# A change to a kernel

A Trainium2 kernel in Tile. Each change is traced through the code before it is run; then its result is given, and at the end why.

## The inputs

From the reference program:

~~~python
D_MODEL = 1024
BATCH = 1
SEQ = 256
DEPTH = 1
EPS = 1e-6
D_RNN = D_MODEL
RNN_BLOCKS = 8
RNN_BW = D_RNN // RNN_BLOCKS
CONV_W = 4
LRU_C = 8.0
N_HEADS = 8
HEAD_DIM = 128
D_ATT = N_HEADS * HEAD_DIM
MOBA_BLOCK = 256
MOBA_TOPK = 3
Q_CHUNK = 16
ROPE_DIMS = HEAD_DIM // 4
ROPE_THETA = 500000.0
N_BRANCH = 2
D_BRANCH = D_MODEL
D_IN = 2 * D_RNN + 3 * D_ATT + N_BRANCH * D_MODEL
N_EXPERTS = 32
TOP_K = 4
D_FF = D_MODEL
SWIGLU_LIMIT = 7.0
SWIGLU_ALPHA = 1.702
EXPERT_ROWS = 256
kernel_name = 'hybrid_rglru_moba_moe_adaln'
_drawn_inputs = setup_inputs
def setup_inputs(seed: int = 0) -> dict:
    key = jax.random.key(seed)
    ks = jax.random.split(key, 32)
    f32 = jnp.float32
    L = DEPTH
    def nrm(k, shape, scale):
        return jax.random.normal(k, shape, f32) * scale
    u = jax.random.uniform(ks[13], (L, D_RNN), f32, 0.9, 0.999)
    a0 = u ** (1.0 / LRU_C)
    return {
        'x': nrm(ks[0], (BATCH, SEQ, D_MODEL), 1.0),
        'c': nrm(ks[1], (BATCH, D_MODEL), 1.0),
        'positions': jnp.tile(jnp.arange(SEQ, dtype=jnp.int32)[None, :], (BATCH, 1)),
        'ada_w': nrm(ks[2], (L, D_MODEL, 6 * D_MODEL), 0.5 * D_MODEL ** -0.5),
        'ada_b': nrm(ks[3], (L, 6 * D_MODEL), 0.01),
        'norm1_g': 1.0 + nrm(ks[4], (L, D_MODEL), 0.02),
        'norm2_g': 1.0 + nrm(ks[5], (L, D_MODEL), 0.02),
        'w_in': nrm(ks[6], (L, D_MODEL, D_IN), D_MODEL ** -0.5),
        'conv_w': nrm(ks[7], (L, CONV_W, D_RNN), CONV_W ** -0.5),
        'conv_b': nrm(ks[8], (L, D_RNN), 0.01),
        'w_rg_a': nrm(ks[9], (L, RNN_BLOCKS, RNN_BW, RNN_BW), RNN_BW ** -0.5),
        'b_rg_a': nrm(ks[10], (L, D_RNN), 0.01),
        'w_rg_x': nrm(ks[11], (L, RNN_BLOCKS, RNN_BW, RNN_BW), RNN_BW ** -0.5),
        'b_rg_x': nrm(ks[12], (L, D_RNN), 0.01),
        'lru_lambda': jnp.log(a0) - jnp.log1p(-a0),
        'q_norm_g': 1.0 + nrm(ks[14], (L, HEAD_DIM), 0.02),
        'k_norm_g': 1.0 + nrm(ks[15], (L, HEAD_DIM), 0.02),
        'b_gate': nrm(ks[16], (L, N_BRANCH, D_MODEL), 0.01),
        'w_branch': nrm(ks[17], (L, N_BRANCH, D_BRANCH, D_MODEL), D_BRANCH ** -0.5),
        'w_out': nrm(ks[18], (L, D_MODEL, D_MODEL), D_MODEL ** -0.5),
        'w_router': nrm(ks[19], (L, D_MODEL, N_EXPERTS), D_MODEL ** -0.5),
        'b_router': nrm(ks[20], (L, N_EXPERTS), 0.01),
        'w_up': nrm(ks[21], (L, N_EXPERTS, D_MODEL, 2 * D_FF), D_MODEL ** -0.5),
        'b_up': nrm(ks[22], (L, N_EXPERTS, 2 * D_FF), 0.01),
        'w_down': nrm(ks[23], (L, N_EXPERTS, D_FF, D_MODEL), D_FF ** -0.5),
        'b_down': nrm(ks[24], (L, N_EXPERTS, D_MODEL), 0.01),
    }
def setup_inputs(seed=0):
    import zlib
    import numpy as np
    out = dict(_drawn_inputs(seed))
    spreads = {}
    factors = {'ada_b': 3.302,
     'norm1_g': 8.0,
     'norm2_g': 13.838,
     'conv_b': 5.976,
     'b_rg_a': 46.395,
     'b_rg_x': 40.402,
     'q_norm_g': 8.0,
     'k_norm_g': 8.0,
     'b_gate': 35.416,
     'b_router': 33.352,
     'b_up': 55.957,
     'b_down': 200.0}
    for name, (base, spread) in spreads.items():
        noise = np.random.default_rng([zlib.crc32(name.encode()), seed]).standard_normal(out[name].shape)
        drawn = base * np.exp(spread * noise) if base else spread * noise
        out[name] = __import__('jax').numpy.asarray(drawn.astype(out[name].dtype))
    for name, factor in factors.items():
        out[name] = (out[name] * factor).astype(out[name].dtype)
    return out
~~~

## The kernel

This version passes the check below. Parts that the changes do not touch are left out, as marked.

~~~python
from contextlib import ExitStack
import concourse.bass as bass
import concourse.tile as tile
from concourse import mybir
F32 = mybir.dt.float32
F32R = mybir.dt.float32r
BF16 = mybir.dt.bfloat16
I32 = mybir.dt.int32
AF = mybir.ActivationFunctionType
ALU = mybir.AluOpType
AX = mybir.AxisListType
ET = mybir.EngineType
PSUM = bass.MemoryType.PSUM
P = 128
D = 1024
S = 256
NT = S // P
KB = D // P
NH = 8
# ... lines 20 to 24 left out
NEG = -1e30
RING_A = 3
SM = {}
_o = 0
for _n, _w in (("c", 8), ("n1", 8), ("n2", 8), ("adab", 32), ("convw", 32), ("convb", 8),
               ("brga", 8), ("brgx", 8), ("lam", 8), ("bgate", 16)):
    SM[_n] = (_o, _o + _w)
    _o += _w
SMW = _o
RV = {}
_o = 0
for _n, _w in (("qg", 128), ("kg", 128), ("brouter", 32), ("freq", 16)):
    RV[_n] = (_o, _o + _w)
    _o += _w
RVW = _o
class Timed:
    RATE = {"act": (0.10, 0.00083), "dve": (0.07, 0.00104), "pool": (0.12, 0.0023), "pe": (0.0, 0.000427)}
    def __init__(self, engine, clock, name):
        self.engine, self.clock, self.name = engine, clock, name
    def __getattr__(self, op):
        f = getattr(self.engine, op)
# ... lines 46 to 56 stand in the diff
            return f(*args, **kw)
        return call
def body(ctx, tc, x, smalls, rowv, pos, ada, w_in, w_rg, w_br, w_out, w_router, adab,
         w_up, b_up, w_down, b_down, out, dump=None):
    nc = tc.nc
    clock = {"pe": 0.0, "act": 0.0, "dve": 0.0, "pool": 0.0}
    V, A = Timed(nc.vector, clock, "dve"), Timed(nc.scalar, clock, "act")
    G, T = Timed(nc.gpsimd, clock, "pool"), Timed(nc.tensor, clock, "pe")
# ... lines 65 to 74 stand in the diff
    sm = const.tile([P, SMW], F32, name="sm")
    nc.sync.dma_start(sm, smalls)
    x_sb = const.tile([P, NT, D], F32, name="x_sb")
    for t in range(NT):
        nc.sync.dma_start(x_sb[:, t, :], x[t * P:(t + 1) * P, :])
    rv = const.tile([P, RVW], F32, name="rv")
    def smc(n, i=None):
        a, b = SM[n]
        return sm[:, a:b] if i is None else sm[:, a + i:a + i + 1]
    def col(w, n):
        return const.tile([P, w], F32, name=n)
    jp = const.tile([P, P], F32, name="jp")
    G.iota(jp, pattern=[[1, P]], base=0, channel_multiplier=-1, allow_small_or_imprecise_dtypes=True)
    ident = const.tile([P, P], F32, name="ident")
    V.tensor_scalar(ident, jp, 0.0, None, op0=ALU.is_equal)
    mhalf = const.tile([P, 16], F32, name="mhalf")
    V.memset(mhalf, -0.5)
    def rsqrt_mean(out_, ss, n):
        w = out_.shape[-1]
        V.tensor_scalar(out_, ss, 1.0 / n, EPS, op0=ALU.mult, op1=ALU.add)
        G.tensor_tensor(out_, out_, mhalf[:, :w], op=ALU.pow)
    silc = col(8, "silc")
    A.activation(silc, smc("c"), AF.Tanh, scale=0.5)
    V.scalar_tensor_tensor(silc, silc, 1.0, smc("c"), op0=ALU.add, op1=ALU.mult)
    silb = const.tile([P, KB, 32], F32, name="silb")
    V.tensor_scalar(silb, silc.unsqueeze(2).to_broadcast([P, KB, 32]), 0.5, None, op0=ALU.mult)
    fl, f1, f2, fa, fps = ExitStack(), ExitStack(), ExitStack(), ExitStack(), ExitStack()
    frL = fl.enter_context(tc.tile_pool(name="frL", bufs=1))
    fr1 = f1.enter_context(tc.tile_pool(name="fr1", bufs=1, side="right"))
    early = fa.enter_context(tc.tile_pool(name="early", bufs=2, side="right"))
    psf = fps.enter_context(tc.tile_pool(name="psf", bufs=2, space=PSUM))
    def w4(name, shape=None, dt=F32):
        return frL.tile(shape or [P, 1024], dt, tag="w4", name=name, bufs=6)
    def w2(name, shape, dt=F32):
        return frL.tile(shape, dt, tag="w2", name=name, bufs=8)
    def mm_ps():
        return psf.tile([P, 4, 256], F32, tag="mm", name="mm", bufs=2)
    def tp_ps():
        return psf.tile([P, 512], F32, tag="tp", name="tp", bufs=2)
    def rg_ps():
        return psf.tile([P, 512], F32, tag="rg", name="rg", bufs=2)
# ... lines 116 to 126 stand in the diff
    at = [0]
    def prefetch(n=1):
        for _ in range(n):
# ... lines 130 to 136 stand in the diff
    nc.sync.dma_start(rv, bass.AP(tensor=rowv.tensor, offset=rowv.offset, ap=[[0, P], [1, RVW]]))
    for g in range(2):
        nc.sync.dma_start(wrg[g], w_rg[g])
    r1 = col(NT, "r1")
    ss1 = col(NT, "ss1")
    xh = [w4(f"xh{t}") for t in range(NT)]
    xhT = [w4("xhT", [P, 4, S]) for h in range(2)]
    for t in range(NT):
        A.activation(xh[t], x_sb[:, t, :], AF.Square, accum_out=ss1[:, t:t + 1])
        rsqrt_mean(r1[:, t:t + 1], ss1[:, t:t + 1], D)
        V.tensor_scalar(xh[t], x_sb[:, t, :], r1[:, t:t + 1], None, op0=ALU.mult)
        for h in range(2):
            tp = tp_ps()
            for j in range(4):
                k = 4 * h + j
                T.transpose(tp[:, j * P:(j + 1) * P], xh[t][:, k * P:(k + 1) * P], ident)
# ... lines 153 to 173 stand in the diff
        c = 2 * (i % 4)
        V.scalar_tensor_tensor(A_[:, c:c + 2], m[:, 2:4], 1.0, smc(gn)[:, c:c + 2], op0=ALU.add, op1=ALU.mult)
    def shift(part, k):
        c = 16 * part + 4 * (k // 2) + k % 2
        return mods[:, c:c + 1]
    h1h = fr1.tile([P, KB, S], F32R, name="h1h")
    h1l = fr1.tile([P, KB, S], F32R, name="h1l")
    h1 = [(h1h[:, k, :], h1l[:, k, :]) for k in range(KB)]
    def make_h1(k):
        hk = w2("hk", [P, S])
        A.activation(hk, xhT[k // 4][:, k % 4, :], AF.Identity, scale=A1[:, k:k + 1], bias=shift(0, k))
        V.tensor_copy(h1[k][0], hk)
        V.tensor_tensor(h1[k][1], hk, h1[k][0].bitcast(F32), op=ALU.subtract)
    def split(piece):
        hi = frL.tile([P, 512], F32R, tag="whi", name="whi", bufs=3)
        lo = frL.tile([P, 512], F32R, tag="wlo", name="wlo", bufs=3)
        acopy(hi, piece)
        V.tensor_tensor(lo, piece, hi.bitcast(F32), op=ALU.subtract)
        return hi, lo
    def tstep(ps, w, hl, k):
        (hi, lo), (wh, wl) = hl, w
        for b in range(4):
            c = slice(b * P, (b + 1) * P)
            first = k == 0 and b % 2 == 0
            T.matmul(ps[:, b, :], wh[:, c], hi, start=first, stop=False, skip_group_check=True)
            T.matmul(ps[:, b, :], wh[:, c], lo, start=False, stop=False, skip_group_check=True)
            T.matmul(ps[:, b, :], wl[:, c], hi, start=False, stop=k == KB - 1, skip_group_check=True)
    def rstep(ps, w, hl, k):
        (hi, lo), (wh, wl) = hl, w
        for t in range(NT):
            c = slice(t * P, (t + 1) * P)
            T.matmul(ps[:, t, :], hi[:, c], wh, start=k == 0, stop=False)
            T.matmul(ps[:, t, :], hi[:, c], wl, start=False, stop=False)
            T.matmul(ps[:, t, :], lo[:, c], wh, start=False, stop=k == KB - 1)
    side = []
    step = [0]
    def spawn(gen, lag=0, front=False):
        side.insert(0 if front else len(side), [gen, step[0] + lag])
    def run_one(ent):
        try:
            lag = next(ent[0])
        except StopIteration:
            side.remove(ent)
            return True
        if lag == "E":
            side.remove(ent)
            side.append(ent)
        ent[1] = step[0] + (lag if isinstance(lag, int) else 1)
        return lag != "W"
    def pump(force=0):
        for ent in list(side):
            late = max(clock["act"], clock["dve"]) - clock["pe"]
            if late > SLACK and force <= 0:
                break
# ... lines 228 to 233 stand in the diff
    def require(*evs):
        while not all(ev in ready for ev in evs):
            assert side, evs
            step[0] += 1
            pump(2)
    def drain():
        while side:
            step[0] += 1
            pump(9)
    LA = 2
    SLACK = 1.0
    class Group:
        def __init__(self, key, kind, hl, ks=range(KB), end=None, ps=None, last=True, need=None, pre=None):
            self.need, self.pre = need or (lambda k: ()), pre or (lambda k: ())
            self.key, self.kind, self.hl, self.ks, self.end, self.ps, self.last = key, kind, hl, list(ks), end, ps, last
    def run_groups(groups):
        steps = [(g, k) for g in groups for k in g.ks]
        ws = {}
        def emit_split(i):
            if i < len(steps):
                g, k = steps[i]
                require(*g.pre(k))
                gr_ = grans[g.key]
                ws[i] = split(gr_[:, k * 512:(k + 1) * 512])
                if g.last and k == g.ks[-1]:
                    grans.pop(g.key)
                    prefetch()
        m = min(clock.values())
        for c in clock:
            clock[c] = m
        for i in range(LA):
            emit_split(i)
        for i, (g, k) in enumerate(steps):
            emit_split(i + LA)
            if k == g.ks[0]:
                if g.ps is None:
                    g.ps = mm_ps()
                g.v = g.ps if g.kind == "t" else g.ps.rearrange("p (t a) b -> p t (a b)", t=NT)
            require(*g.need(k))
            hl = g.hl(k) if callable(g.hl) else g.hl[k]
            (tstep if g.kind == "t" else rstep)(g.v, ws.pop(i), hl, k)
            step[0] += 1
# ... lines 276 to 284 stand in the diff
    px0, px1 = mm_ps(), mm_ps()
    X0, X1 = ("i", 0), ("i", 1)
    identb = const.tile([P, P], BF16, name="identb")
    maskb = const.tile([P, P], BF16, name="maskb")
    trib = const.tile([P, P], BF16, name="trib")
    onesb = const.tile([P, P], BF16, name="onesb")
    sel = const.tile([96, NE], BF16, name="sel")
    iota = const.tile([P, CAP], F32, name="iota")
    rsel = const.tile([P, P], F32, name="rsel")
    ang = const.tile([P, NT, HALF], F32, name="ang")
    posf = col(NT, "posf")
    cos2 = const.tile([P, NT, 2, HALF], F32, name="cos2")
    sin2 = const.tile([P, NT, 2, HALF], F32, name="sin2")
    rr = const.tile([P, 2, NT, HALF], F32, name="rr")
    kk = const.tile([P, NT, HALF], F32, name="kk")
    sp2, spm4 = col(8, "sp2"), col(8, "spm4")
    t0, t1, t2 = col(8, "t0"), col(8, "t1"), col(8, "t2")
    hba, hbx, hbg = col(8, "hba"), col(8, "hbx"), col(16, "hbg")
    def prep():
        fr = rv[:, RV["freq"][0]:RV["freq"][1]]
# ... lines 305 to 339 left out
            V.scalar_tensor_tensor(r_, kk, -C2, r_, op0=ALU.mult, op1=ALU.add)
            V.scalar_tensor_tensor(r_, kk, -C3, r_, op0=ALU.mult, op1=ALU.add)
            if i:
                V.tensor_scalar(r_, r_, 1.5707963267948966, None, op0=ALU.add)
            V.tensor_scalar(r_, r_, PI, -PI, op0=ALU.min, op1=ALU.max)
            yield
        for i, dst in enumerate((sin2, cos2)):
            A.activation(dst[:, :, 1, :], rr[:, i], AF.Sin)
            G.tensor_scalar(dst[:, :, 0, :], dst[:, :, 1, :], float(2 * i - 1), None, op0=ALU.mult)
        G.tensor_copy(identb, ident)
        V.tensor_scalar(maskb, jp, 0.0, NEG, op0=ALU.is_gt, op1=ALU.mult)
        V.tensor_scalar(trib, jp, 0.0, None, op0=ALU.is_gt)
        yield
        G.memset(onesb, 1.0)
        for i in range(3):
            G.tensor_copy(sel[32 * i:32 * i + 32, :], identb[32 * i:32 * i + 32, 32 * i:32 * i + 32])
        G.iota(iota, pattern=[[1, CAP]], base=0, channel_multiplier=0, allow_small_or_imprecise_dtypes=True)
        G.memset(rsel, 0.0)
        for q in range(4):
            G.memset(rsel[32 * q:32 * q + (1 if q else 2), :], 1.0)
# ... lines 360 to 376 stand in the diff
    fa.close()
    fr2 = f2.enter_context(tc.tile_pool(name="fr2", bufs=1, side="right", reuse_waits="tile"))
    def e4(name, shape=None, dt=F32):
        return fr2.tile(shape or [P, 1024], dt, tag="e4", name=name, bufs=4)
    hrnn = [fr2.tile([P, 4, S], F32, tag=f"yr{g}", name=f"hrnn{g}") for g in range(2)]
    yr = [None, None]
    v_sb = fr2.tile([P, NT, D], F32, name="v_sb")
    qT = frL.tile([P, NH, S], F32, tag="qT", name="qT")
    kT = frL.tile([P, NH, S], F32, tag="kT", name="kT")
    def rnn(g, ps):
        xr = w4("xr", [P, 4, S])
        acopy(xr[:, :2], ps[:, :2])
        V.tensor_copy(xr[:, 2:], ps[:, 2:])
        yield "E"
        xc = w4("xc", [P, 4, S])
        for b in range(4):
            n = 4 * g + b
            A.activation(xc[:, b, :], xr[:, b, :], AF.Identity, scale=smc("convw", n), bias=smc("convb", n))
            for i in range(1, 4):
                V.scalar_tensor_tensor(xc[:, b, i:], xr[:, b, :S - i], smc("convw", 8 * i + n), xc[:, b, i:],
                                       op0=ALU.mult, op1=ALU.add)
            yield
        thx = e4("thx", [P, 4, S])
        s_ = e4("s_", [P, 4, S])
# ... lines 401 to 412 stand in the diff
            yield
        V.scalar_tensor_tensor(a_, a_, 1.0, s_, op0=ALU.add, op1=ALU.mult)
        A.activation(s_, s_, AF.Sqrt)
        yield
        V.tensor_scalar(a_, a_, -1.0, 1.0, op0=ALU.mult, op1=ALU.add)
        yield
        V.scalar_tensor_tensor(thx, thx, 1.0, xc, op0=ALU.add, op1=ALU.mult)
        yield
        V.scalar_tensor_tensor(s_, a_, 1.0, s_, op0=ALU.add, op1=ALU.mult)
        V.memset(s_[:, :, 0:1], 1.0)
        yield
        V.scalar_tensor_tensor(thx, thx, 0.5, s_, op0=ALU.mult, op1=ALU.mult)
        yield
        for b in range(4):
            V.tensor_tensor_scan(hrnn[g][:, b, :], a_[:, b, :], thx[:, b, :], 0.0, op0=ALU.mult, op1=ALU.add)
            if b % 2:
                yield
        ready.add(("hrnn", g))
    def qk_norm(n, gname, dst, ps):
        rows = [w2("qrow", [P, 4, HD]) for t in range(NT)]
# ... lines 433 to 435 left out
            pv = ps[:, t, :].rearrange("p (h d) -> p h d", d=HD)
            V.tensor_copy(rows[t], pv)
            sq = w2("sq", [P, 4, HD])
            for j in range(4):
                A.activation(sq[:, j, :], pv[:, j, :], AF.Square, accum_out=ssq[:, t, j:j + 1])
            yield "E" if t else 1
        rsqrt_mean(rq.rearrange("p t h -> p (t h)"), ssq.rearrange("p t h -> p (t h)"), HD)
        yield 2
        gr_ = rv[:, RV[gname][0]:RV[gname][1]]
        for t in range(NT):
            V.tensor_tensor(rows[t], rows[t], rq[:, t, :].unsqueeze(2).to_broadcast([P, 4, HD]), op=ALU.mult)
            V.tensor_tensor(rows[t], rows[t], gr_.unsqueeze(1).to_broadcast([P, 4, HD]), op=ALU.mult)
            ro = w2("ro", [P, 2, 4, 2 * HALF])
            c2 = cos2[:, t].rearrange("p a b -> p (a b)").unsqueeze(1).to_broadcast([P, 4, 2 * HALF])
            G.tensor_tensor(ro[:, 0], rows[t][:, :, :2 * HALF], c2, op=ALU.mult)
            for hf in range(2):
                s2 = sin2[:, t, hf, :].unsqueeze(1).to_broadcast([P, 4, HALF])
                G.tensor_tensor(ro[:, 1, :, hf * HALF:(hf + 1) * HALF],
                                rows[t][:, :, (1 - hf) * HALF:(2 - hf) * HALF], s2, op=ALU.mult)
            G.tensor_tensor(rows[t][:, :, :2 * HALF], ro[:, 0], ro[:, 1], op=ALU.add)
# ... lines 456 to 464 stand in the diff
    def take_v(n, ps):
        ready.add(("v", n))
        for t in range(NT):
            (V.tensor_copy if t else acopy)(v_sb[:, t, 512 * n:512 * n + 512], ps[:, t, :])
        yield
    scale = HD ** -0.5
    ya = []
    def attend(hp):
        yield from wait(("qg", hp // 2), ("kg", hp // 2), ("v", hp // 2), "prep")
# ... lines 474 to 480 stand in the diff
            sm_ = frL.tile([P, 2], F32, tag="smx", name="smx", bufs=3)
            for i in range(2):
                h = 2 * hp + i
# ... lines 484 to 492 stand in the diff
            V.reciprocal(sm_, sm_)
            for i in range(2):
                V.tensor_scalar(pr[:, i, :L], pr[:, i, :L], sm_[:, i:i + 1], None, op0=ALU.mult)
# ... lines 496 to 515 stand in the diff
            ready.add(("ya", h))
            yield
    def gelu_mul(g, ps):
        gr_ = w4("gr", [P, 4, S])
        tt = w4("tt", [P, 4, S])
        acopy(gr_, ps)
        yield "E"
        A.activation(tt, gr_, AF.Square)
        yield
# ... lines 525 to 530 stand in the diff
        yield
        yield from wait(("hrnn", g))
        V.scalar_tensor_tensor(tt, tt, 0.5, hrnn[g], op0=ALU.mult, op1=ALU.mult)
        hi = fr2.tile([P, 4, S], F32R, tag=f"yr{g}", name=f"yrh{g}")
        lo = fr2.tile([P, 4, S], F32R, tag=f"yrl{g}", name=f"yrl{g}")
        yr[g] = (hi, lo)
        acopy(hi, tt)
        yield
        V.tensor_tensor(lo, tt, hi.bitcast(F32), op=ALU.subtract)
        ready.add(("yr", g))
        yield
    g_rows = {}
# ... lines 543 to 566 stand in the diff
        c = n // NE
        b0 = w2("b0", [P, 512])[:n]
        bp = frL.tile([P, 3, 512], BF16, tag="w4", name="bp", bufs=6)[:n]
        nc.gpsimd.dma_start(b0, src.rearrange("e (c j) -> (e c) j", j=512))
        yield 4
        for i in range(3):
            V.tensor_copy(bp[:, i, :], b0)
            if i < 2:
                V.tensor_tensor(b0, b0, bp[:, i, :], op=ALU.subtract)
            for j in range(c):
                nc.gpsimd.dma_start(dst[32 * i:32 * i + 32, j * 512:(j + 1) * 512], bp[j:n:c, i, :])
            yield
    wr = const.tile([P, KB, NE], F32, name="wr")
    crow = const.tile([P, NE], F32, name="crow")
    def router_prep():
        nc.gpsimd.dma_start(wr, w_router)
        yield from wait(*[("ada", i) for i in range(4, 8)])
        cb = w4("cb", [P, KB, P])
        yield
# ... lines 586 to 594 stand in the diff
        def run():
            for g in gens:
                yield from g
        return run()
    mix = {}
    m0 = [None, None]
    ths = {}
    def gates(br, g, ps):
        th = w4("gate", [P, 4, S])
        ths[br, g] = th
        for b in range(4):
            n = 8 * br + 4 * g + b
            A.activation(th[:, b, :], ps[:, b, :], AF.Tanh, scale=0.5, bias=hbg[:, n:n + 1])
            if b % 2:
                yield
        ready.add(("th", br, g))
    def zmul(br, g, pz):
        yield from wait(("th", br, g))
        th = ths[br, g]
        for h in range(2):
            c = slice(2 * h, 2 * h + 2)
            V.scalar_tensor_tensor(th[:, c], th[:, c], 1.0, pz[:, c], op0=ALU.add, op1=ALU.mult)
            if br == 0:
                m0[g] = th
                yield
                continue
            V.tensor_tensor(m0[g][:, c], m0[g][:, c], th[:, c], op=ALU.add)
            if not mix:
                mix["h"] = frL.tile([P, KB, S], F32R, tag="qT", name="mxh")
                mix["l"] = frL.tile([P, KB, S], F32R, tag="kT", name="mxl")
            o = slice(4 * g + 2 * h, 4 * g + 2 * h + 2)
            A.activation(mix["h"][:, o, :], m0[g][:, c], AF.Copy, scale=0.5)
            V.scalar_tensor_tensor(mix["l"][:, o, :], m0[g][:, c], 0.5, mix["h"][:, o, :].bitcast(F32),
                                   op0=ALU.mult, op1=ALU.subtract)
            ready.add(("mix", g, h))
            yield
    def scale_out(n):
        yield from wait(("g1b", n))
        gr_ = grans[("o", n)]
        for k in range(KB):
            c = slice(k * 512, (k + 1) * 512)
            G.tensor_tensor(gr_[:, c], gr_[:, c], g1b[:, n, :], op=ALU.mult)
# ... lines 637 to 667 stand in the diff
        def end(v):
            if (br, g) == (0, 0):
                spawn(bias3(bup, b_up, P))
            if (br, g) == (0, 1):
                spawn(bias3(bdn, b_down, 64))
                spawn(router_prep())
            if br == 1:
                spawn(scale_out(g), 2)
            return zmul(br, g, v)
        return end
    for br in range(2):
        for g in range(2):
            order += [Group(("i", 10 + 2 * br + g), "t", h1, end=lambda v, br=br, g=g: gates(br, g, v)),
                      Group(("b", 2 * br + g), "t", yparts(ya if br else yr), end=z_end(br, g),
                            need=(lambda k: [("ya", k)]) if br else (lambda k: [("yr", k // 4)]))]
    Y = x_sb
    ssn = const.tile([P, NT, 2], F32, name="ssn")
    r2 = col(NT, "r2")
    lg = const.tile([P, NT, NE], F32, name="lg")
    x1T = {}
# ... lines 688 to 700 stand in the diff
        A.activation(sq, Y[:, t, 512 * n:512 * n + 512], AF.Square, accum_out=ssn[:, t, n:n + 1])
    def wo_end(ps):
        for t in range(NT):
# ... lines 704 to 710 stand in the diff
    slots = []
    eg = []
    def nxt(n=1):
        for _ in range(n):
            if len(eg) < len(nxt_src):
                i = len(eg)
                eg.append(load(nxt_src[i], slots[i % len(slots)]))
    run_groups(order)
    drain()
    f2.close()
    f1.close()
    ringB = ctx.enter_context(tc.tile_pool(name="ringB", bufs=3, side="right", reuse_waits="tile"))
    slots += [ringA, ringB, ringB, ringB, ringA, ringA]
    nxt(4)
    mixp = lambda k: (mix["h"][:, k, :], mix["l"][:, k, :])
    wo = [Group(("o", n), "r", mixp, end=wo_end if n == 0 else None, pre=lambda k, n=n: [("so", n, k)],
                need=lambda k: [("mix", k // 4, k % 4 // 2)]) for n in range(2)]
    run_groups(wo)
    drain()
    nxt(2)
    pl = [rg_ps(), rg_ps()]
# ... lines 732 to 738 stand in the diff
    for t in range(NT):
        for k in range(KB):
            T.matmul(pl[t][:, :NE], x1T[k // 4][:, k % 4, t * P:(t + 1) * P], wr[:, k, :],
                     start=k == 0, stop=k == KB - 1)
        V.scalar_tensor_tensor(lg[:, t, :], pl[t][:, :NE], r2[:, t:t + 1], crow, op0=ALU.mult, op1=ALU.add)
    fps.close()
    fl.close()
    ringC = ctx.enter_context(tc.tile_pool(name="ringC", bufs=2, side="right", reuse_waits="tile"))
    slots += [ringC, ringC]
    wk = ctx.enter_context(tc.tile_pool(name="wk", bufs=2, reuse_waits="tile"))
    pse = ctx.enter_context(tc.tile_pool(name="pse", bufs=1, space=PSUM))
    nxt(2)
    gate = const.tile([P, NT, NE], F32, name="gate")
    Mk = const.tile([P, NT, NE], F32, name="Mk")
    Mb = const.tile([P, NT, NE], BF16, name="Mb")
    posn = const.tile([P, NT, NE], F32, name="posn")
    gsum = col(NT, "gsum")
    nmx = col(NT, "nmx")
    x2h = wk.tile([P, NT, D], F32R, name="x2h", bufs=1)
    x2l = wk.tile([P, NT, D], F32R, name="x2l", bufs=1)
    m8x = const.tile([P, NT, 8], F32, name="m8x")
    G.memset(m8x, 3e38)
    for t in range(NT):
# ... lines 762 to 768 left out
        A.activation(x2h[:, t, :], Y[:, t, :], AF.Copy, scale=r2[:, t:t + 1])
        A.activation(gate[:, t, :], lg[:, t, :], AF.Exp, bias=nmx[:, t:t + 1])
    pp = pse.tile([P, 512], F32, tag="tt", name="pp")[:, :3 * NE].rearrange("p (a b) -> p a b", b=NE)
    T.matmul(pp[:, 0, :], trib, Mb[:, 0, :], start=True, stop=False, skip_group_check=True)
    T.matmul(pp[:, 1, :], onesb, Mb[:, 0, :], start=False, stop=False, skip_group_check=True)
    T.matmul(pp[:, 1, :], trib, Mb[:, 1, :], start=False, stop=False, skip_group_check=True)
    T.matmul(pp[:, 2, :], onesb, Mb[:, 0, :], start=False, stop=False, skip_group_check=True)
    T.matmul(pp[:, 2, :], onesb, Mb[:, 1, :], start=False, stop=True, skip_group_check=True)
# ... lines 777 to 782 left out
    def al(pool, shape, dt, tag, bufs):
        if cache[0] is None:
            return pool.tile(shape, dt, tag=tag, name=tag, bufs=bufs)
        i = cache[1].get(tag, 0)
        cache[1][tag] = i + 1
        key = (tag, i % (1 if tag in ("xTe", "pg") else bufs))
        if key not in cache[0]:
            cache[0][key] = pool.tile(shape, dt, tag=tag, name=tag, bufs=bufs)
        return cache[0][key]
    def onehot(pairs, w):
        oh = al(wk, [P, NT, 2 * CAP], F32R, "oh", 2)
        for t in range(NT):
            for i, (e, off) in enumerate(pairs):
# ... lines 796 to 798 left out
    def gather_half(xT, oh, n, hh):
        pg = al(pse, [P, 4, P], F32, "ga", 2)
        for j in range(4):
            k = 4 * hh + j
            i = 0
            for t in range(NT):
                for src in (x2h, x2l):
                    T.matmul(pg[:, j, :n], src[:, t, k * P:(k + 1) * P], oh[:, t, :n],
                             start=j == 0 and i == 0, stop=i == 3, skip_group_check=True)
                    i += 1
        for j in range(4):
            k = 4 * hh + j
            if j % 2:
                V.tensor_scalar(xT[:, k, :n], pg[:, j, :n], A2[:, k:k + 1], shift(1, k), op0=ALU.mult, op1=ALU.add)
            else:
                A.activation(xT[:, k, :n], pg[:, j, :n], AF.Identity, scale=A2[:, k:k + 1], bias=shift(1, k))
# ... lines 815 to 827 left out
    def up(e, xT, c0, wu, w, p, ac):
# ... lines 829 to 832 left out
        def cols(src, base, q):
            if ng == 2:
                return src[:, base + q * 512:base + (q + 1) * 512]
            v = src[:, base + (q // 2) * 512:base + (q // 2 + 1) * 512].rearrange("p (a c) -> p a c", a=2)
# ... lines 837 to 840 left out
        for q in range(ng):
            T.matmul(outp(q), selb, cols(bup, p * D, q), start=True, stop=False, skip_group_check=True,
                     tile_position=(0, w * q))
        for k in range(KB):
            for q in range(ng):
                T.matmul(outp(q), xT[:, k, c0:c0 + w], cols(wu[2 * p + k // 4], (k % 4) * D, q),
# ... lines 847 to 857 left out
    def scat_mats(pg, w):
        ng = P // w
        res = {}
        for h in range(ng // 2):
            po = al(pse, [P, 512], F32, "tt", 1).rearrange("p (a b) -> p a b", b=P)
            for i in range(2):
                q = 2 * h + i
                for t in range(NT):
                    a = P - w - w * q
                    T.transpose(po[:, 2 * i + t, :], pg[:, t, a:a + P], ident)
            og = al(wk, [P, 4, P], F32, "og", 2)
            acopy(og, po)
# ... lines 870 to 873 left out
    def act_T(ac, w):
# ... lines 875 to 877 left out
        for j in range(nj):
            T.transpose(pt_[:, j * P:(j + 1) * P], ac[:, j * P:(j + 1) * P], ident)
# ... lines 880 to 885 left out
    def down(pd, aT, wdp, w, p):
        ng = P // w
        n = D // ng
        for i in range(4):
            for q in range(ng):
                T.matmul(pd[w * q:w * q + w, :n], aT[:, i, :w], wdp[:, i * D + q * n:i * D + (q + 1) * n],
                         start=False, stop=p == 1 and i == 3, skip_group_check=True, tile_position=(0, w * q))
    def down_bias(e, w):
# ... lines 894 to 897 left out
        for q in range(ng):
            T.matmul(pd[w * q:w * q + w, :n], selb, bdn[:, q * n:(q + 1) * n],
                     start=True, stop=False, skip_group_check=True, tile_position=(0, w * q))
        return pd
    def scatter(pd, og, w, after=None):
# ... lines 903 to 907 left out
        else:
            for q in range(ng):
                r = slice(w * q, w * q + w)
                V.tensor_tensor(ds[r, :n], pd[r, :n], g2b[r, (q % 2) * n:(q % 2 + 1) * n], op=ALU.mult)
        for q in range(ng):
            for t in range(NT):
                sc = al(pse, [P, 512], F32, "sc", 2)[:, :n]
                T.matmul(sc, og[q, t], ds[:, :n], start=True, stop=True)
                yv = Y[:, t, q * n:(q + 1) * n]
                V.tensor_tensor(yv, yv, sc, op=ALU.add)
                if after is not None:
                    after(t, q, yv)
    SUB = 32
    NSUB = (S - CAP) // SUB
# ... lines 922 to 932 left out
    def write_out(t, q, yv):
        nc.sync.dma_start(out[t * P:(t + 1) * P, q * 512:(q + 1) * 512], yv)
    oh = onehot([(0, 0), (1, 0)], CAP)
    for t in range(NT):
        V.scalar_tensor_tensor(x2l[:, t, :], Y[:, t, :], r2[:, t:t + 1], x2h[:, t, :].bitcast(F32),
# ... lines 938 to 943 left out
    for e in range(NE):
# ... lines 945 to 947 left out
        cv = nc.values_load(cnt[0:1, e:e + 1], engines=engs, min_val=0, max_val=S)
        pg = slots_of(e, 0, CAP)
        acs = []
        for p in range(2):
            ac = al(wk, [P, 256], F32, "ac", 2)
            up(e, xT, c0, wu, CAP, p, ac)
            acs.append(ac)
# ... lines 955 to 979 left out
def layout(i):
# ... lines 981 to 983 left out
    def colv(v):
        return v.reshape(-1, P).T
# ... lines 986 to 1008 left out
    return {
        "x": a("x")[0], "smalls": sm, "rowv": rowv, "pos": a("positions")[0].reshape(NT, P).T, "ada": ada,
# ... lines 1011 to 1013 left out
def kernel(**inputs):
    import numpy as np
    import concourse.bacc as _bacc
    from concourse.bass_utils import run_bass_kernel_spmd as _run
    nc = _bacc.Bacc("TRN2", target_bir_lowering=False, num_devices=1)
    arrays, args = {}, {}
    for name, v in layout(inputs).items():
        v = np.ascontiguousarray(v)
        arrays[f"in_{name}"] = v
        args[name] = nc.dram_tensor(f"in_{name}", v.shape, mybir.dt.from_np(v.dtype), kind="ExternalInput").ap()
    args["out"] = nc.dram_tensor("out", (S, D), F32, kind="ExternalOutput").ap()
    with tile.TileContext(nc) as tc, ExitStack() as ctx:
        body(ctx, tc, **args)
    r = _run(nc, [arrays], core_ids=[0])
    return r.results[0]["out"].reshape(1, S, D)
~~~

## The check

Each version is built for the chip and then run in the instruction-level simulator with its race detector on. The run must end, and the outputs must be finite and agree with the reference within bounds. A version can fail by a data race, a semaphore race, a deadlock, NaN or inf, wrong values, a read of memory that it has not written, or a refusal by the build. The simulator fills memory that was never written with NaN and refuses most reads of bytes that still belong to an earlier tile. Tile gives a tile its slot at its first write; tiles of one tag take their slots in the order in which the code first writes them, while other ready work may be reordered; a deadlock over slots is found when the kernel is built.

## Change 1, to the kernel above

~~~diff
--- before.py
+++ after.py
@@ -46,11 +46,17 @@
         def call(*args, **kw):
             o = args[0] if args else kw["out"]
             n = 1
-            for d in o.shape[1:]:
-                n *= d
+            for a in (o, *args[1:2]):
+                m = 1
+                for d in getattr(a, "shape", (1,))[1:]:
+                    m *= d
+                n = max(n, m)
             fixed, each = self.RATE[self.name]
             if self.name == "pe":
                 dt = args[1].dtype
+                n = 1
+                for d in o.shape[1:]:
+                    n *= d
                 n *= 4 if dt == F32 and op == "matmul" else 2 if dt == F32 else 1
                 n *= o.shape[0] / P
             self.clock[self.name] += fixed + each * n
@@ -65,10 +71,12 @@
     ctx.enter_context(tc.manual_schedule())
     const = ctx.enter_context(tc.tile_pool(name="const", bufs=1))
     ringA = ctx.enter_context(tc.tile_pool(name="ringA", bufs=RING_A))
-    def load(src, pool=None):
+    def load(src, pool=None, cut=1):
         pool = pool or ringA
         g = pool.tile([P, 4096], F32, tag="gran", name="gran")
-        nc.sync.dma_start(g, src)
+        for h in range(cut):
+            c = slice(h * 4096 // cut, (h + 1) * 4096 // cut)
+            nc.sync.dma_start(g[:, c], src[:, c])
         return g
     pos_i = const.tile([P, NT], I32, name="pos_i")
     nc.scalar.dma_start(pos_i, pos)
@@ -116,11 +124,15 @@
     def acopy(o, i):
         A.activation(o, i, AF.Copy)
     seq = [("a", 0), ("i", 0), ("e", 1), ("e", 2), ("i", 1), ("e", 3)]
-    for n, w in enumerate((2, 4, 6, 3, 5, 7, 8, 9)):
-        seq += [("i", w), ("a", 4 + n)]
+    later = [("i", 2), ("i", 4), ("i", 6), ("i", 3), ("i", 5), ("i", 7), ("i", 8), ("i", 9)]
     for br in range(2):
         for g in range(2):
-            seq += [("i", 10 + 2 * br + g), ("b", 2 * br + g)]
+            later += [("i", 10 + 2 * br + g), ("b", 2 * br + g)]
+    after = {}
+    for n in range(8):
+        after[later[(3 * n) // 2]] = 4 + n
+    for w in later:
+        seq += [w] + ([("a", after[w])] if w in after else [])
     seq += [("o", 0), ("o", 1)]
     srcs = {"a": ada, "e": ada, "i": w_in, "b": w_br, "o": w_out}
     grans = {}
@@ -130,7 +142,7 @@
             if at[0] < len(seq):
                 k, i = seq[at[0]]
                 at[0] += 1
-                grans[("a" if k == "e" else k, i)] = load(srcs[k][i], early if k == "e" else ringA)
+                grans[("a" if k == "e" else k, i)] = load(srcs[k][i], early if k == "e" else ringA, 2)
     prefetch(2)
     wrg = [w4("wrg", [P, 2, 4, P]) for g in range(2)]
     prefetch(3)
@@ -153,21 +165,29 @@
             (V.tensor_copy if h else acopy)(xhT[h][:, :, t * P:(t + 1) * P], tp.rearrange("p (j s) -> p j s", j=4))
     mods = const.tile([P, 32], F32, name="mods")
     A1, A2 = col(8, "A1"), col(8, "A2")
-    def ada_mm(i, pf=1):
+    def ada_mm(i, pf, ps):
         g = grans.pop(("a", i))
-        ps = rg_ps()
         for k in range(KB):
             q = k % 4
             T.matmul(ps[32 * q:32 * q + 32, :], silb[:, k, :], g[:, k * 512:(k + 1) * 512],
                      start=k < 4, stop=k >= 4, skip_group_check=True, tile_position=(0, 32 * q))
+        prefetch(pf)
+    def ada_R(ps):
         R = w2("adaR", [P, 512])
         acopy(R, ps)
-        prefetch(pf)
         return R
+    def ada_now(i, pf):
+        ps = rg_ps()
+        ada_mm(i, pf, ps)
+        return ada_R(ps)
     def ada_tr(i, R, A_, gn):
         tp = tp_ps()
+        ada_t1(R, tp)
+        ada_t2(i, tp, A_, gn)
+    def ada_t1(R, tp):
         for j in range(4):
             T.transpose(tp[:, j * P:(j + 1) * P], R[:, j * P:(j + 1) * P], ident)
+    def ada_t2(i, tp, A_, gn):
         m = mods[:, 4 * i:4 * i + 4]
         V.tensor_reduce(m, tp.rearrange("p (j q r) -> p j q r", j=4, r=32)[:, :, :, 0], axis=AX.X, op=ALU.add)
         V.tensor_tensor(m, m, smc("adab")[:, 4 * i:4 * i + 4], op=ALU.add)
@@ -228,6 +248,14 @@
             if ent[1] <= step[0] and run_one(ent):
                 force -= 1
     ready = set()
+    held = {"tp": 0, "rg": 0}
+    def take(kind):
+        while held[kind] >= 2:
+            yield "W"
+        held[kind] += 1
+        return tp_ps() if kind == "tp" else rg_ps()
+    def give(kind):
+        held[kind] -= 1
     def wait(*evs):
         while not all(ev in ready for ev in evs):
             yield "W"
@@ -276,9 +304,11 @@
             if k == g.ks[-1] and g.end is not None:
                 e = g.end(g.v)
                 if e is not None:
-                    spawn(e, front=True)
+                    spawn(e, lag=1, front=True)
+                if g.key in after:
+                    spawn(ada_side(after[g.key]), front=True)
             pump()
-    R = ada_mm(0, 0)
+    R = ada_now(0, 0)
     ada_tr(0, R, A1, "n1")
     make_h1(0)
     make_h1(1)
@@ -360,17 +390,17 @@
         ready.add("prep")
     spawn(prep(), 1)
     run_groups([Group(X0, "t", h1, (0, 1), ps=px0, last=False)])
-    R = ada_mm(1, 2)
+    R = ada_now(1, 2)
     ada_tr(1, R, A1, "n1")
     make_h1(2)
     make_h1(3)
-    R = ada_mm(2, 0)
+    R = ada_now(2, 0)
     run_groups([Group(X0, "t", h1, (2, 3), ps=px0, last=False)])
     ada_tr(2, R, A1, "n1")
     make_h1(4)
     make_h1(5)
     run_groups([Group(X0, "t", h1, (4, 5), ps=px0, last=False), Group(X1, "t", h1, range(4), ps=px1, last=False)])
-    R = ada_mm(3, 0)
+    R = ada_now(3, 0)
     ada_tr(3, R, A1, "n1")
     make_h1(6)
     make_h1(7)
@@ -401,12 +431,14 @@
         a_ = w4("a_", [P, 4, S])
         for b in range(4):
             n = 4 * g + b
-            pr = rg_ps()
+            pr = yield from take("rg")
             T.matmul(pr[:, :S], wrg[g][:, 0, b, :], xc[:, b, :], start=True, stop=False, skip_group_check=True)
             T.matmul(pr[:, S:], wrg[g][:, 1, b, :], xc[:, b, :], start=False, stop=True, skip_group_check=True)
+            yield
             tha = w2("tha", [P, S])
             A.activation(tha, pr[:, :S], AF.Tanh, scale=0.5, bias=hba[:, n:n + 1])
             A.activation(thx[:, b, :], pr[:, S:], AF.Tanh, scale=0.5, bias=hbx[:, n:n + 1])
+            give("rg")
             yield
             A.activation(s_[:, b, :], tha, AF.Tanh, scale=sp2[:, n:n + 1], bias=sp2[:, n:n + 1])
             A.activation(a_[:, b, :], tha, AF.Exp, scale=spm4[:, n:n + 1], bias=spm4[:, n:n + 1])
@@ -456,9 +488,11 @@
             yield
         yield 2
         for t in range(NT):
-            tp = tp_ps()
+            tp = yield from take("tp")
             for j in range(4):
                 T.transpose(tp[:, j * P:(j + 1) * P], rows[t][:, j, :], ident)
+            yield
+            give("tp")
             acopy(dst[:, 4 * n:4 * n + 4, t * P:(t + 1) * P], tp.rearrange("p (j s) -> p j s", j=4))
             yield
         ready.add((gname, n))
@@ -474,7 +508,7 @@
         prs = []
         for t in range(NT):
             L = (t + 1) * P
-            ps = rg_ps()
+            ps = yield from take("rg")
             pr = w2("prob", [P, 2, S])
             prs.append(pr)
             mx = frL.tile([P, 2], F32, tag="mx", name="mx", bufs=3)
@@ -484,9 +518,12 @@
                 T.matmul(ps[:, i * S:i * S + L], qT[:, h, t * P:(t + 1) * P], kT[:, h, :L],
                          start=i == 0, stop=False, skip_group_check=True)
                 T.matmul(ps[:, i * S + t * P:i * S + L], identb, maskb, start=False, stop=True, skip_group_check=True)
+            yield
             sv = ps.rearrange("p (i s) -> p i s", i=2)[:, :, :L]
             V.tensor_reduce(mx, sv, axis=AX.X, op=ALU.max)
             V.tensor_scalar(mx, mx, -scale, None, op0=ALU.mult)
+            yield
+            give("rg")
             for i in range(2):
                 A.activation(pr[:, i, :L], sv[:, i, :], AF.Exp, scale=scale, bias=mx[:, i:i + 1], accum_out=sm_[:, i:i + 1])
             yield
@@ -496,20 +533,25 @@
             yield
         for i in range(2):
             h = 2 * hp + i
-            tp = tp_ps()
+            tp = yield from take("tp")
             T.transpose(tp[:, :P], prs[0][:, i, :P], ident)
             T.transpose(tp[:, P:2 * P], prs[1][:, i, :P], ident)
             T.transpose(tp[:, 2 * P:3 * P], prs[1][:, i, P:], ident)
+            yield
+            give("tp")
             pT = w2("pT", [P, 3 * P])
             (V.tensor_copy if i else acopy)(pT, tp[:, :3 * P])
             yield
-            po = tp_ps()
+            po = yield from take("tp")
             T.matmul(po[:, :S], v_sb[:, 0, h * P:(h + 1) * P], pT[:, :S], start=True, stop=False, skip_group_check=True)
             T.matmul(po[:, P:S], v_sb[:, 1, h * P:(h + 1) * P], pT[:, S:], start=False, stop=True, skip_group_check=True)
             if h % 4 == 0:
                 ya.append((e4("yah", [P, 4, S], F32R), e4("yal", [P, 4, S], F32R)))
+            yield
+            give("tp")
             yt = w2("ya", [P, S])
             acopy(yt, po[:, :S])
+            yield
             hi, lo = ya[-1][0][:, h % 4, :], ya[-1][1][:, h % 4, :]
             V.tensor_copy(hi, yt)
             V.tensor_tensor(lo, yt, hi.bitcast(F32), op=ALU.subtract)
@@ -525,6 +567,7 @@
         V.tensor_scalar(tt, tt, 0.044715, 1.0, op0=ALU.mult, op1=ALU.add)
         yield
         V.tensor_tensor(tt, tt, gr_, op=ALU.mult)
+        yield
         A.activation(tt, tt, AF.Tanh, scale=0.7978845608028654)
         yield
         V.scalar_tensor_tensor(tt, tt, 1.0, gr_, op0=ALU.add, op1=ALU.mult)
@@ -543,24 +586,34 @@
     g1b = frL.tile([P, 2, 512], F32, name="g1b")
     g2b = const.tile([P, 512], F32, name="g2b")
     def ada_side(i):
-        R = ada_mm(i)
+        ps = yield from take("rg")
+        ada_mm(i, 1, ps)
+        yield
+        give("rg")
+        R = ada_R(ps)
+        yield
         if i < 8:
-            yield 2
-            ada_tr(i, R, A2, "n2")
+            tp = yield from take("tp")
+            ada_t1(R, tp)
+            yield
+            give("tp")
+            ada_t2(i, tp, A2, "n2")
             ready.add(("ada", i))
             return
-        yield
         nc.gpsimd.dma_start(R[1:2, :], adab[i - 8:i - 7, :])
         yield 8
-        rp = rg_ps()
+        rp = yield from take("rg")
         if i < 10:
             T.matmul(rp, rsel, R, start=True, stop=True)
+            yield
             V.tensor_copy(g1b[:, i - 8, :], rp)
             ready.add(("g1b", i - 8))
         else:
             q = slice(64 * (i - 10), 64 * (i - 9))
             T.matmul(rp[q, :], rsel[:, :64], R, start=True, stop=True, tile_position=(0, q.start))
+            yield
             V.tensor_copy(g2b[q, :], rp[q, :])
+        give("rg")
     bup = const.tile([96, 2 * D], BF16, name="bup")
     bdn = const.tile([96, D], BF16, name="bdn")
     def bias3(dst, src, n):
@@ -586,9 +639,11 @@
         for k in range(KB):
             G.tensor_copy(cb[:, k, :], shift(1, k).to_broadcast([P, P]))
         yield 6
-        pc = rg_ps()
+        pc = yield from take("rg")
         for k in range(KB):
             T.matmul(pc[:, :NE], cb[:, k, :], wr[:, k, :], start=k == 0, stop=k == KB - 1)
+        yield
+        give("rg")
         V.tensor_tensor(crow, pc[:, :NE], rv[:, RV["brouter"][0]:RV["brouter"][1]], op=ALU.add)
         G.tensor_tensor(wr, wr, A2.unsqueeze(2).to_broadcast([P, KB, NE]), op=ALU.mult)
     def then(*gens):
@@ -637,31 +692,28 @@
             ready.add(("so", n, k))
             if k % 2:
                 yield
-    def qk_end(n, gname, dst, ai):
+    def qk_end(n, gname, dst):
         def end(v):
-            spawn(ada_side(ai), front=True)
             return qk_norm(n, gname, dst, v)
         return end
-    def v_end(n, ai):
+    def v_end(n):
         def end(v):
-            spawn(ada_side(ai), front=True)
             spawn(then(attend(2 * n), attend(2 * n + 1)), 1)
             return take_v(n, v)
         return end
-    def gr_end(g, ai):
+    def gr_end(g):
         def end(v):
-            spawn(ada_side(ai), front=True)
             return gelu_mul(g, v)
         return end
     order = [Group(X1, "t", h1, (4, 5), ps=px1, last=False),
              Group(X0, "t", h1, (6, 7), ps=px0, end=lambda v: rnn(0, v)),
              Group(X1, "t", h1, (6, 7), ps=px1, end=lambda v: rnn(1, v))]
     for n in range(2):
-        order += [Group(("i", 2 + n), "r", h1, end=qk_end(n, "qg", qT, 4 + 3 * n)),
-                  Group(("i", 4 + n), "r", h1, end=qk_end(n, "kg", kT, 5 + 3 * n)),
-                  Group(("i", 6 + n), "r", h1, end=v_end(n, 6 + 3 * n))]
+        order += [Group(("i", 2 + n), "r", h1, end=qk_end(n, "qg", qT)),
+                  Group(("i", 4 + n), "r", h1, end=qk_end(n, "kg", kT)),
+                  Group(("i", 6 + n), "r", h1, end=v_end(n))]
     for g in range(2):
-        order.append(Group(("i", 8 + g), "t", h1, end=gr_end(g, 10 + g)))
+        order.append(Group(("i", 8 + g), "t", h1, end=gr_end(g)))
     def yparts(y):
         return lambda k: tuple(p[:, k % 4, :] for p in y[k // 4])
     def z_end(br, g):
@@ -688,13 +740,13 @@
     def resid(n, t, ps):
         yv = Y[:, t, 512 * n:512 * n + 512]
         V.tensor_tensor(yv, yv, ps[:, t, :], op=ALU.add)
-    def x1_T(n, t):
+    def x1_T1(n, t, tp):
+        yv = Y[:, t, 512 * n:512 * n + 512]
+        for j in range(4):
+            T.transpose(tp[:, j * P:(j + 1) * P], yv[:, j * P:(j + 1) * P], ident)
+    def x1_T2(n, t, tp):
         if n not in x1T:
             x1T[n] = w4("x1T", [P, 4, S])
-        yv = Y[:, t, 512 * n:512 * n + 512]
-        tp = tp_ps()
-        for j in range(4):
-            T.transpose(tp[:, j * P:(j + 1) * P], yv[:, j * P:(j + 1) * P], ident)
         (V.tensor_copy if t else acopy)(x1T[n][:, :, t * P:(t + 1) * P], tp.rearrange("p (j s) -> p j s", j=4))
     def x1_ss(n, t):
         sq = w2("sq2", [P, 512])
@@ -704,7 +756,11 @@
             resid(0, t, ps)
         yield 2
         for t in range(NT):
-            x1_T(0, t)
+            tp = yield from take("tp")
+            x1_T1(0, t, tp)
+            yield
+            give("tp")
+            x1_T2(0, t, tp)
             x1_ss(0, t)
             yield
     nxt_src = [(w_up[e, j] if j < 4 else w_down[e, j - 4]) for e in range(NE) for j in range(6)]
@@ -732,7 +788,9 @@
     for t in range(NT):
         resid(1, t, wo[1].v)
     for t in range(NT):
-        x1_T(1, t)
+        tp = tp_ps()
+        x1_T1(1, t, tp)
+        x1_T2(1, t, tp)
         x1_ss(1, t)
         V.tensor_tensor(r2[:, t:t + 1], ssn[:, t, 0:1], ssn[:, t, 1:2], op=ALU.add)
         rsqrt_mean(r2[:, t:t + 1], r2[:, t:t + 1], D)
~~~

### Trace

**Step 1. Hunks in order.**
- `Timed`: the cost size becomes the larger of the output and `args[1]`; the "pe" size is still taken from the output.
- `load`: gains `cut`; `prefetch` loads a gran as two halves on the sync queue.
- `seq`/`later`/`after`: new order of the grans, and of the groups that spawn `ada_side`.
- `ada_mm`, `ada_R`, `ada_now`, `ada_t1`, `ada_t2`: former code cut into parts (tags rg, tp, w2).
- `held`/`take`/`give`: a Python count for the tags tp and rg.
- `run_groups`: the end generator gets `lag=1`; `ada_side` is spawned through `after`.
- - `rnn`, `qk_norm`, `attend`, `ada_side`, `router_prep`, `wo_end`: `take`, yields and `give` around matmul and evacuation; `gelu_mul`: one more yield.
- `x1_T` is split in two; the `*_end` functions lose their ada argument.

**Step 2. Cost model.** `getattr(a, "shape", (1,))[1:]` gives an empty tail for a float, so `V.memset(mhalf, -0.5)` counts 16. For "pe", `n` is reset from `o` before the dtype factor, so matmul costs do not change. Only the `pump` decisions move. No operand changes.

**Step 3. Split load.** With `cut=2` the slices are 0:2048 and 2048:4096, covering all 4096 columns. Both halves are written before any read is traced, and a reader depends on the half that it reads. `load(nxt_src[i], ...)` keeps `cut=1`. Each half is 128 partitions by 8 KiB. Closed by `c = slice(h * 4096 // cut, (h + 1) * 4096 // cut)`.

**Step 4. Gran order.** `later` is i2, i4, i6, i3, i5, i7, i8, i9, i10, b0, i11, b1, i12, b2, i13, b3. `(3*n)//2` gives 0, 1, 3, 4, 6, 7, 9, 10, so a4..a11 follow i2, i4, i3, i5, i8, i9, b0, i11. All eight are spawned once, since `after` holds the same keys as `Group.key`.

Could `grans[g.key]` be missing? `ringA` has 3 slots. At the start it holds a0, i0, i1; `ada_now(1, 2)` loads e3 into `early` and i2 into the ring. X0's end loads a4, X1's loads i4, and i2's loads a5, leaving a4, i4, a5. Group i4 finds its gran. If a4 were still unused at the end of i4, that pop loads i6, which comes next. A miss needs three ada grans to lie unused together, for example a4, a5 and a6 past all of i6 and i3. `ada_side` is at the front of `side` and needs only an rg place, so 16 steps or more suffice. At the tail, b2's pop loads o0 before `scale_out(0)`, which is spawned at b2's end with lag 2; b3's pop covers o1 in the same way.

**Step 5. Does `take`/`give` keep PSUM slots safe?** tp and rg have two slots each. A third tile should not have its first write issued ahead of the reads of the oldest, or the PE queue could wait for a reader that waits behind it. In most places `give` comes before the read: `give("tp")` then `acopy(dst[...])`; `give("rg")` then the two Exp activations; `give("rg")` then `R = ada_R(ps)`. No yield lies between, so no other generator can take before those reads are traced. In `rnn` and at the end of `ada_side`, `give` follows the reads. The slot release then orders the next matmul behind the read, so bank sharing by two engines is also covered.

Can takers block each other? Each generator gives before it takes again; `ada_side` gives its first rg before taking tp or the second rg. No cycle forms. Starvation of `ada_side` by the two `rnn` generators is also out: after `give("rg")` an `rnn` yields twice before its next take, and ada stands in front.

**Step 6. Bare `tp_ps`/`rg_ps`.** `ada_now` runs before any taker is spawned: only `prep` is in `side`. The last `x1_T1(1, ...)` and `pl` come after `drain()`, with the counts back at zero.

**Step 7. `lag=1` and the mm tag.** There are two slots, px0 and px1. Group i2 takes a third tile, so the reads of px0 in `rnn(0)` should be traced before i2's first matmul. X0 ends at step s; `rnn(0)` is eligible at s+1 and s+2, the two steps of X1. i2 writes after s+2. The margin is two pumps, where formerly there were three.

Can `late > SLACK` block both? A step costs the PE 12·256·0.000427 = 1.31 us, against 0.60 for DVE and 0.53 for ACT, so `late` falls by about 0.7 per step. Clocks are level at the start of the call, with two splits (1.2) ahead. After that, only `prep` adds work, and `pump` stops once `late` passes 1.0. A printed `prep` segment adds some 0.5 us at most, so s+1 begins near 0.8 and s+2 lower. `rnn(0)` was inserted at index 0 and is tested first. Its first segment copies both halves of px0. The unprinted prep segments cannot be costed, but the vectors are at most 32 wide. This closes with a margin. Later groups have eight steps.

**Step 8. Slots of w4, e4, w2.** `rnn` now has four more yields. Its e4 tiles (thx, s_ twice) fill all four slots, and `yah` needs one. Both `rnn` entries precede the attend chain in `side`, and about 28 segments from X0's end stand against attend's first write near step 45, after k0's norm. So the order holds by priority.

w4: wrg twice, then xc and a_ twice, makes six; gelu's tiles come some 58 steps later.

w2 has eight slots. Around i4: two tha, four qrow, one adaR and one transient make eight. Later, two attend chains hold 3 each (prob twice, pT or ya), plus adaR 8 and 9, again eight. Near b0 and i11, adaR 10 and 11 may overlap with b0 while both chains still run, which would be nine. That needs both chains at their peak after step 90, when the first should be ending. Ada spawns are now less dense than the earlier one per group. This one stays a possibility rather than a finding.

**Step 9. Data order.** `ada_side(10)` and `(11)` write disjoint halves of `g2b`. `rsel` is made in `prep`, long before a8. `x1T[n]` is still created before its write. `crow` reads `pc` right after `give`, with no yield between.

**Step 10. Weighing.** No illegal operand and no unwritten read was found, and the arithmetic is unchanged. What remains is slot pressure. The riskiest access is i2's first matmul into px0's slot, closed by `spawn(e, lag=1, front=True)` with two pumps left and `acopy(xr[:, :2], ps[:, :2])` in the first segment. The forecast is a pass; should it fail, a slot deadlock on w2 or mm at build would come first.

Verdict before the run: it passes the check (chance of passing: 75 in 100).

### Result

The version read memory that it had not written, or went out of bounds.

~~~text
RuntimeError: Attempt to read data for sbuf tensor yah_1417 (id: 258) accessed memory that's potentially conflicting with
  - s__718 (line 410, 
~~~

## Trying a fix

The message, cut after its first entry, says a read of yah_1417 met bytes still belonging to s__718. Line 410 belongs to s__718 and is, by the hunk counts, the `fr2.tile` call in `e4`, whose four slots `s_` and `yah` share. So a head slice of that `yah` was never written. Two attend chains run interleaved, and each picks its pair by `ya[-1]`. Once the second chain appends at head 4, a late head of the first, such as 3, lands in the second pair, while `yparts` reads the first through `y[k // 4]`. The likely trigger is the added yields, foremost the one between `ya.append(...)` and `ya[-1]`. A repair must bind each head to its pair. Keying by `h // 4` does so under any interleaving and keeps the yields; `m0`, `ths` and `x1T` are already indexed.

~~~diff
--- before.py
+++ after.py
@@ -503,5 +503,5 @@
         yield
     scale = HD ** -0.5
-    ya = []
+    ya = {}
     def attend(hp):
         yield from wait(("qg", hp // 2), ("kg", hp // 2), ("v", hp // 2), "prep")
@@ -547,5 +547,5 @@
             T.matmul(po[:, P:S], v_sb[:, 1, h * P:(h + 1) * P], pT[:, S:], start=False, stop=True, skip_group_check=True)
             if h % 4 == 0:
-                ya.append((e4("yah", [P, 4, S], F32R), e4("yal", [P, 4, S], F32R)))
+                ya[h // 4] = (e4("yah", [P, 4, S], F32R), e4("yal", [P, 4, S], F32R))
             yield
             give("tp")
@@ -553,5 +553,5 @@
             acopy(yt, po[:, :S])
             yield
-            hi, lo = ya[-1][0][:, h % 4, :], ya[-1][1][:, h % 4, :]
+            hi, lo = ya[h // 4][0][:, h % 4, :], ya[h // 4][1][:, h % 4, :]
             V.tensor_copy(hi, yt)
             V.tensor_tensor(lo, yt, hi.bitcast(F32), op=ALU.subtract)
~~~

Each head now writes the pair that `yparts` reads, and `("ya", h)` becomes ready only after both writes. No yield, tile or slot count changes; the four `yah` and `yal` tiles still follow the four `rnn` tiles. The build had already got past its slot check, though the second pair's first write may move from one chain to the other. The remaining risk is a later fault that the stopped simulation hid, which weighs little against a direct match. Chance of passing: 88 in 100.

The patched version passed the check.

The pass confirms that indexing each pair by `h // 4` cures the fault. It gives up nothing of the change, and no other printed place needs the same mend. Which head was lost stays unproven, and the patched version was not run on a chip. One phrase is wrong: "foremost the one between `ya.append(...)` and `ya[-1]`". Two yields stand between those lines, each adding 4 of a chain's 20 new yields, and a late head takes the wrong pair whenever the other chain has appended before it reads `ya[-1]`.

## Why change 1 failed

The writer's last element must name the pair that the reader finds by `k // 4`; the rule comes from the code, the refusal from the checker. Short chains, 16 yields against 24 steps between spawns, likely protected the lines before.

A chip would be harmed too (not run): the code sends that head's output to the wrong tile, and the branch matmul takes leftover bytes.

The trace in hindsight. Step 8 went wrong, and step 10 repeated it with "no unwritten read was found". Step 8 supposed "two attend chains" alive together, but used that only for w2 slots and never asked what `ya[-1]` names then. The diff prints that line as context, with new yields around it, and `yparts` prints the reader's index.

Counting would have shown it. After its opening wait a chain now has 36 yields (eight in the row loop and ten in the head loop, twice). Without stalls, head 3 reaches its write after 18 + 8 + 5 + 4 = 35, while head 4 appends after 24 + 8 + 2 = 34. Head 3 is the likely victim.

Step 8's closing of e4 by priority spoke of when slots are taken, not of which tile is written. Its possible ninth w2 tile did not end in a deadlock: the patched version keeps those allocations and passed. Step 10's fallback, a slot deadlock, was also the wrong failure. Step 4 has a small slip without effect: once the ada grans are used, b2's pop loads o0 and the pop of `("i", 13)` loads o1, so b3's pop loads nothing.

To carry over. When added yields lengthen generators that run interleaved, recount how long each lives, and check every shared "last element" index such as `ya[-1]` against the index its reader uses.
